# A change to a kernel

A Trainium2 kernel in Tile for eight cores. Each change is traced through the code before it is run; then its result is given, and at the end why.

## The inputs

From the reference program:

~~~python
D_MODEL = 1024
BATCH = 1
SEQ = 512
DEPTH = 1
ML_HEADS = 4
ML_HEAD_DIM = 128
ML_WIDTH = ML_HEADS * ML_HEAD_DIM
ML_CHUNK = 64
CONV_WIDTH = 4
AT_HEADS = 8
AT_HEAD_DIM = 64
AT_WIDTH = AT_HEADS * AT_HEAD_DIM
MIX_WIDTH = ML_WIDTH + AT_WIDTH
MOBA_BLOCK = 256
MOBA_TOPK = 3
MOBA_QCHUNK = 64
EPS = 1e-6
PROJ_SIZES = (2 * ML_WIDTH, ML_WIDTH, ML_WIDTH, ML_WIDTH, ML_HEADS, ML_HEADS, AT_WIDTH, AT_WIDTH, AT_WIDTH, AT_WIDTH)
PROJ_WIDTH = 4 * ML_WIDTH + ML_WIDTH + 2 * ML_HEADS + 4 * AT_WIDTH
kernel_name = 'hybrid_mlstm_moba_alibi'
_drawn_inputs = setup_float32
def setup_float32(seed: int = 0) -> dict:
    key = jax.random.key(0)
    ks = jax.random.split(key, 12)
    f32 = jnp.float32
    x = jax.random.normal(ks[0], (BATCH, SEQ, D_MODEL), f32)
    norm_w = 1.0 + 0.05 * jax.random.normal(ks[1], (DEPTH, D_MODEL), f32)
    w_in = jax.random.normal(ks[2], (DEPTH, D_MODEL, PROJ_WIDTH), f32) * D_MODEL ** -0.5
    b_igate = 0.1 * jax.random.normal(ks[3], (DEPTH, ML_HEADS), f32)
    b_fgate = jnp.linspace(3.0, 6.0, ML_HEADS, dtype=f32)[None, :] + 0.1 * jax.random.normal(ks[4], (DEPTH, ML_HEADS), f32)
    conv_w = jax.random.normal(ks[5], (DEPTH, CONV_WIDTH, 2 * ML_WIDTH), f32) * CONV_WIDTH ** -0.5
    conv_b = 0.02 * jax.random.normal(ks[6], (DEPTH, 2 * ML_WIDTH), f32)
    mlstm_norm_w = 1.0 + 0.05 * jax.random.normal(ks[7], (DEPTH, ML_WIDTH), f32)
    q_norm_w = 1.0 + 0.05 * jax.random.normal(ks[8], (DEPTH, AT_HEAD_DIM), f32)
    k_norm_w = 1.0 + 0.05 * jax.random.normal(ks[9], (DEPTH, AT_HEAD_DIM), f32)
    w_out = jax.random.normal(ks[10], (DEPTH, MIX_WIDTH, D_MODEL), f32) * MIX_WIDTH ** -0.5
    return {'x': x, 'norm_w': norm_w, 'w_in': w_in, 'b_igate': b_igate, 'b_fgate': b_fgate,
            'conv_w': conv_w, 'conv_b': conv_b, 'mlstm_norm_w': mlstm_norm_w,
            'q_norm_w': q_norm_w, 'k_norm_w': k_norm_w, 'w_out': w_out}
def setup_float32(seed=0):
    import zlib
    import numpy as np
    out = dict(_drawn_inputs(seed))
    spreads = {}
    factors = {'b_igate': 200.0, 'conv_b': 7.187, 'mlstm_norm_w': 3.007, 'q_norm_w': 8.0, 'k_norm_w': 8.0}
    for name, (base, spread) in spreads.items():
        noise = np.random.default_rng([zlib.crc32(name.encode()), seed]).standard_normal(out[name].shape)
        drawn = base * np.exp(spread * noise) if base else spread * noise
        out[name] = __import__('jax').numpy.asarray(drawn.astype(out[name].dtype))
    for name, factor in factors.items():
        out[name] = (out[name] * factor).astype(out[name].dtype)
    return out
def setup_inputs():
    return {k: jnp.asarray(v).astype(jnp.bfloat16) for k, v in setup_float32(0).items()}
~~~

## The kernel

This version passes the check below.

~~~python
import concourse.bass as bass
from concourse import mybir
from concourse.replica_groups import get_cc_xor_peer_info
BF = mybir.dt.bfloat16
F32 = mybir.dt.float32
OP = mybir.AluOpType
AF = mybir.ActivationFunctionType
ET = mybir.EngineType
NEG = -1e30
EPS = 1e-6
LNEXP = "natural_log_exp_and_others"
EXPTANH = "exp_and_others"
def input_shard_spec():
    return {}
def _bc(col, n):
    return col.unsqueeze(2).broadcast_to([128, col.shape[1], n])
class _Arm:
    def __init__(self, tc, sb, ps, C, ins, pid):
        self.tc, self.nc, self.sb, self.psp, self.C, self.ins, self.pid = tc, tc.nc, sb, ps, C, ins, pid
    def ps(self, shape, dt, name):
        return self.psp.tile(shape, dt, name=name, tag="b", bufs=6)
    def t(self, shape, dt, name):
        return self.sb.tile(shape, dt, name=name)
    def warm(self, n, w=512):
        for _ in range(n):
            self.nc.tensor.matmul(self.C["pw"][:, 0:w], self.C["ones"][:], self.C["wz"][:, 0:w], start=True, stop=True)
    def cols(self, rows, n, name):
        nc = self.nc
        pv = self.ps([128, n], BF, "p" + name)
        nc.tensor.transpose(pv[:], rows[0:n, :], self.C["ident"][0:n, 0:n])
        c = self.t([128, n], F32, name)
        nc.vector.tensor_copy(c[:], pv[:])
        return c
    def front(self):
        nc, C, xt = self.nc, self.C, self.C["xt"]
        xT = self.xT = self.t([128, 8, 512], BF, "xT")
        ss = self.ss = self.t([128, 4], F32, "ss")
        ja = self.t([128, 1024], BF, "ja")
        jd = self.t([128, 1024], BF, "jd")
        self.warm(5)
        nw = self.cols(C["rows"], 8, "nwc")
        def square(i, eng):
            if eng == 0:
                nc.scalar.activation(ja[:], xt[:, i, :], AF.Square, accum_out=ss[:, i:i + 1])
            else:
                nc.vector.tensor_tensor_reduce(jd[:], xt[:, i, :], xt[:, i, :], 1.0, 0.0, OP.mult, OP.add, ss[:, i:i + 1])
        square(0, 0)
        square(1, 1)
        for hf in range(2):
            pts = [self.ps([128, 4, 256], BF, f"pt{hf}{b}") for b in range(2)]
            for u in range(2):
                for k in range(8):
                    nc.tensor.transpose(pts[k % 2][:, k // 2, u * 128:(u + 1) * 128], xt[:, 2 * hf + u, k * 128:(k + 1) * 128], C["ident"][:])
            for k in range(8):
                dst, src = xT[:, k, hf * 256:(hf + 1) * 256], pts[k % 2][:, k // 2, :]
                if k % 2 == 0:
                    nc.scalar.mul(dst, src, nw[:, k:k + 1])
                else:
                    nc.vector.tensor_scalar_mul(dst, src, nw[:, k:k + 1])
        self.warm(6)
        square(2, 0)
        square(3, 1)
        L = self.t([128, 4], F32, "L")
        rs = self.rs = self.t([128, 4], F32, "rs")
        nc.scalar.activation(L[:], ss[:], AF.Ln, bias=C["eps"][:], scale=1.0 / 1024)
        nc.scalar.activation(rs[:], L[:], AF.Exp, scale=-0.5)
    def halve(self):
        hrs = self.t([128, 4], F32, "hrs")
        self.nc.gpsimd.tensor_scalar_mul(hrs[:], self.rs[:], 0.5)
        return hrs
    def arm(self, sb, pid):
        self.sb, self.pid = sb, pid
        return self
    def proj_cm(self, w, name, mid=None, at=1):
        p = self.ps([128, 512], F32, name)
        for k in range(8):
            self.nc.tensor.matmul(p[:], w[:, k, :], self.xT[:, k, :], start=(k == 0), stop=(k == 7))
            if mid and k == at:
                mid()
        return p
    def proj_tm(self, w, i, n, name):
        p = self.ps([128, n], F32, name)
        for k in range(8):
            self.nc.tensor.matmul(p[:], self.xT[:, k, i * 128:(i + 1) * 128], w[:, k, :], start=(k == 0), stop=(k == 7))
        return p
    def finish(self, y, i, scale, eng):
        nc = self.nc
        pt = self.ps([128, 128], BF, "pty")
        nc.tensor.transpose(pt[:], y, self.C["ident"][:])
        dst = self.C["send"][:, i // 2, i % 2, :, :]
        src = pt[:].unsqueeze(1).broadcast_to([128, 4, 128])
        if eng == 0:
            nc.scalar.mul(dst, src, scale)
        else:
            nc.vector.tensor_scalar_mul(dst, src, scale)
def _mlstm(A, load_wout):
    tc, nc, C, ins, pid = A.tc, A.nc, A.C, A.ins, A.pid
    w_in = ins["w_in"]
    def sect(off):
        return w_in[0, :, bass.ds(pid * 128 + off, 128)].rearrange("(k p) c -> p k c", p=128)
    wv = A.t([128, 8, 136], BF, "wv")
    wq = A.t([128, 8, 128], BF, "wq")
    wk = A.t([128, 8, 128], BF, "wk")
    woz = A.t([128, 8, 256], BF, "woz")
    cb = A.t([1, 2, 128], BF, "cb")
    gb = A.t([128, 8], BF, "gb")
    rows = A.t([16, 128], BF, "rowsm")
    nc.sync.dma_start(out=wv[:, :, 128:136], in_=w_in[0, :, 2560:2568].rearrange("(k p) c -> p k c", p=128))
    nc.sync.dma_start(out=wv[:, :, 0:128], in_=sect(1024))
    nc.sync.dma_start(out=gb[:, 0:4], in_=ins["b_igate"][0:1, :].broadcast_to([128, 4]))
    nc.sync.dma_start(out=gb[:, 4:8], in_=ins["b_fgate"][0:1, :].broadcast_to([128, 4]))
    nc.sync.dma_start(out=rows[0:4, :], in_=ins["conv_w"][0, :, bass.ds(pid * 128, 128)])
    nc.sync.dma_start(out=rows[4:8, :], in_=ins["conv_w"][0, :, bass.ds(pid * 128 + 512, 128)])
    nc.sync.dma_start(out=wq[:], in_=sect(0))
    nc.sync.dma_start(out=rows[8:9, :], in_=ins["mlstm_norm_w"][0:1, bass.ds(pid * 128, 128)])
    nc.sync.dma_start(out=cb[:], in_=ins["conv_b"][0:1, :].rearrange("o (h c) -> o h c", h=2)[:, :, bass.ds(pid * 128, 128)])
    nc.sync.dma_start(out=wk[:], in_=sect(512))
    nc.sync.dma_start(out=woz[:, :, 0:128], in_=sect(1536))
    nc.sync.dma_start(out=woz[:, :, 128:256], in_=sect(2048))
    load_wout(0, pid)
    ident, ones, identF, onesF, trilF, zer = (C[n] for n in ("ident", "ones", "identF", "onesF", "trilF", "zer"))
    idb = identF[:].unsqueeze(1).broadcast_to([128, 4, 128])
    vb = A.t([128, 4, 129], BF, "vb")
    nc.gpsimd.memset(vb[:, :, 128:129], 1.0)
    xps = [A.t([128, 516], BF, f"xp{n}") for n in range(2)]
    for n in range(2):
        nc.gpsimd.memset(xps[n][:, 0:4], 0.0)
    rs = A.rs
    hrs = A.halve()
    wq4 = A.t([128, 1], F32, "wq4")
    dg = A.t([128, 8, 128], BF, "dg")
    g = A.t([128, 2, 4], F32, "g")
    gbd = gb[:].rearrange("p (a b) -> p a b", a=2)[:, :, bass.ds(pid, 1)].rearrange("p a b -> p (a b)")
    for i in range(4):
        pv = A.proj_tm(wv, i, 136, "pvt")
        if i == 0:
            dgR = A.t([128, 4, 128], F32, "dgR")
            nc.vector.tensor_mul(dgR[:], idb, _bc(rs[:], 128))
        gd = pv[:, 128:136].rearrange("p (a b) -> p a b", a=2)[:, :, bass.ds(pid, 1)].rearrange("p a b -> p (a b)")
        nc.vector.scalar_tensor_tensor(g[:, :, i], gd, rs[:, i:i + 1], gbd, OP.mult, OP.add)
        nc.scalar.mul(vb[:, i, 0:128], pv[:, 0:128], rs[:, i:i + 1])
        if i == 3:
            cols = A.cols(rows, 9, "mc")
            for n in range(8):
                nc.gpsimd.tensor_scalar_mul(dg[:, n, :], ident[:], cols[:, n:n + 1])
            nc.gpsimd.tensor_scalar_mul(wq4[:], cols[:, 8:9], 0.25)
    gi, gf = g[:, 0, :], g[:, 1, :]
    nf = A.t([128, 4], F32, "nf")
    nc.vector.scalar_tensor_tensor(nf[:], gf, -1.0, gf, OP.mult, OP.max)
    nc.scalar.activation(nf[:], nf[:], AF.Exp, scale=-1.0)
    nc.scalar.activation(nf[:], nf[:], AF.Ln, bias=1.0)
    lf = A.t([128, 4], F32, "lf")
    nc.vector.scalar_tensor_tensor(lf[:], gf, 0.0, nf[:], OP.min, OP.subtract)
    lc = A.t([128, 4], F32, "lc")
    nc.vector.tensor_tensor_scan(lc[:], lf[:], zer[:, 0:4], 0.0, OP.add, OP.add)
    pR = A.ps([128, 512], F32, "pR")
    nc.tensor.matmul(pR[:], onesF[:], dgR[:].rearrange("p a b -> p (a b)"), start=True, stop=True)
    rsb = A.t([128, 512], F32, "rsb")
    nc.scalar.copy(rsb[:], pR[:])
    nc.scalar.preload_act_table_set(EXPTANH)
    bc = A.t([128, 4], F32, "bc")
    ac = A.t([128, 4], F32, "ac")
    dgA = A.t([128, 4, 128], F32, "dgA")
    def cumsum():
        pb = A.ps([128, 4], F32, "pb")
        nc.tensor.matmul(pb[:], trilF[:], lf[:], start=True, stop=False)
        nc.tensor.matmul(pb[:], onesF[:], lc[:], start=False, stop=True)
        nc.vector.tensor_copy(bc[:], pb[:])
        nc.vector.tensor_sub(ac[:], gi, bc[:])
        nc.vector.tensor_mul(dgA[:], idb, _bc(ac[:], 128))
    pq = A.proj_cm(wq, "pq", mid=cumsum)
    nc.vector.tensor_mul(xps[0][:, 4:516], pq[:], rsb[:])
    pA = A.ps([128, 512], F32, "pA")
    nc.tensor.matmul(pA[:], onesF[:], dgA[:].rearrange("p a b -> p (a b)"), start=True, stop=True)
    M = A.t([128, 512], F32, "M")
    nc.vector.tensor_tensor_scan(M[:], pA[:], zer[:], 0.0, OP.max, OP.max)
    pk = A.proj_cm(wk, "pk")
    W = [A.t([128, 512 - 128 * j], F32, f"W{j}") for j in range(4)]
    def weights(j):
        nc.scalar.activation(W[j][:], M[:, 128 * j:512], AF.Exp, bias=ac[:, j:j + 1], scale=-1.0)
        nc.gpsimd.affine_select(W[j][:, 0:128], W[j][:, 0:128], pattern=[[1, 128]], compare_op=OP.is_ge, fill=0.0, base=0, channel_multiplier=-1)
    def conv(n):
        pc = A.ps([128, 512], F32, f"pc{n}")
        nc.tensor.matmul(pc[:], cb[:, n, :], C["orow"][:], start=True, stop=False)
        for t in range(4):
            nc.tensor.matmul(pc[:], dg[:, 4 * n + t, :], xps[n][:, 1 + t:513 + t], start=False, stop=(t == 3))
        e = A.t([128, 512], F32, f"e{n}")
        nc.scalar.activation(e[:], pc[:], AF.Tanh, scale=0.5)
        s = A.t([128, 512], BF, f"s{n}")
        nc.vector.scalar_tensor_tensor(s[:], e[:], 1.0, pc[:], OP.add, OP.mult)
        return s
    weights(0)
    nc.vector.tensor_mul(xps[1][:, 4:516], pk[:], rsb[:])
    E = A.t([128, 4], F32, "E")
    mj = A.t([128, 128], F32, "mj")
    for i in range(4):
        nc.vector.tensor_tensor_reduce(mj[:], M[:, i * 128:(i + 1) * 128], identF[:], 1.0, 0.0, OP.mult, OP.add, E[:, i:i + 1])
    nc.vector.tensor_add(E[:], E[:], bc[:])
    qT = conv(0)
    nc.scalar.activation(E[:], E[:], AF.Exp, scale=-1.0)
    nc.gpsimd.tensor_scalar_min(E[:], E[:], 1e18)
    th = A.t([128, 4, 256], F32, "th")
    zs = A.t([128, 4, 128], F32, "zs")
    hs = A.t([128, 4, 128], F32, "hs")
    def gates(i):
        p = A.proj_tm(woz, i, 256, "poz")
        nc.scalar.activation(th[:, i, :], p[:], AF.Tanh, scale=hrs[:, i:i + 1])
        nc.vector.scalar_tensor_tensor(zs[:, i, :], th[:, i, 128:256], 1.0, p[:, 128:256], OP.add, OP.mult)
        nc.gpsimd.tensor_scalar_mul(zs[:, i, :], zs[:, i, :], rs[:, i:i + 1])
    gates(0)
    weights(1)
    kT = conv(1)
    gates(1)
    weights(2)
    gates(2)
    gates(3)
    nc.scalar.preload_act_table_set(LNEXP)
    weights(3)
    P, pS = [], []
    def score(j):
        n = 512 - 128 * j
        p = A.ps([128, 512], F32, f"pS{j}")
        nc.tensor.matmul(p[:, 0:n], kT[:, 128 * j:128 * j + 128], qT[:, 128 * j:512], start=True, stop=True)
        pS.append(p)
        P.append(A.t([128, n], BF, f"P{j}"))
    def decay(j, a, b):
        nc.vector.scalar_tensor_tensor(P[j][:, a:b], pS[j][:, a:b], 0.25 * 128 ** -0.5, W[j][:, a:b], OP.mult, OP.mult)
    pns = []
    def context(h):
        pn = A.ps([128, 2, 129], F32, f"pn{h}")
        for i in range(2 * h, 2 * h + 2):
            for j in range(i + 1):
                nc.tensor.matmul(pn[:, i % 2, :], P[j][:, 128 * (i - j):128 * (i - j) + 128], vb[:, j, :], start=(j == 0), stop=(j == i))
        pns.append(pn)
    def head(h):
        d = A.t([128, 2], F32, f"dn{h}")
        s = A.t([128, 2], F32, f"s2{h}")
        r = A.t([128, 2], F32, f"r{h}")
        sl = slice(2 * h, 2 * h + 2)
        den = pns[h][:, :, 128:129].rearrange("p a b -> p (a b)")
        nc.vector.scalar_tensor_tensor(hs[:, sl, :], th[:, sl, 0:128], 1.0, pns[h][:, :, 0:128], OP.add, OP.mult)
        nc.vector.scalar_tensor_tensor(d[:], den, -1.0, E[:, sl], OP.mult, OP.max)
        nc.vector.tensor_max(d[:], d[:], den)
        nc.vector.scalar_tensor_tensor(d[:], d[:], EPS, d[:], OP.mult, OP.mult)
        for u in range(2):
            sq = A.t([128, 128], F32, f"sq{h}{u}")
            nc.scalar.activation(sq[:], hs[:, 2 * h + u, :], AF.Square, scale=512 ** -0.5, accum_out=s[:, u:u + 1])
        for u in range(2):
            nc.scalar.activation(r[:, u:u + 1], s[:, u:u + 1], AF.Ln, bias=d[:, u:u + 1])
        nc.scalar.activation(r[:], r[:], AF.Exp, scale=-0.5)
        return r
    def gated(h):
        sl = slice(2 * h, 2 * h + 2)
        nc.vector.tensor_mul(hs[:, sl, :], hs[:, sl, :], zs[:, sl, :])
    def out(h, r):
        for u in range(2):
            i = 2 * h + u
            y = A.t([128, 128], BF, f"y{i}")
            if u == 0:
                nc.vector.tensor_scalar_mul(y[:], hs[:, i, :], r[:, u:u + 1])
            else:
                nc.scalar.mul(y[:], hs[:, i, :], r[:, u:u + 1])
            A.finish(y[:], i, wq4[:], 1 - u)
    score(0)
    score(1)
    score(2)
    score(3)
    decay(0, 0, 256)
    decay(1, 0, 384)
    context(0)
    decay(0, 256, 512)
    decay(2, 0, 256)
    decay(3, 0, 128)
    context(1)
    A.warm(4)
    r0 = head(0)
    gated(0)
    out(0, r0)
    A.post(0)
    A.warm(4)
    r1 = head(1)
    gated(1)
    out(1, r1)
def _attn(A, load_wout):
    tc, nc, C, ins, pid = A.tc, A.nc, A.C, A.ins, A.pid
    w_in = ins["w_in"]
    def sect(off):
        return w_in[0, :, bass.ds(pid * 128 + (off - 512), 128)].rearrange("(k p) c -> p k c", p=128)
    wt = {n: A.t([128, 8, 128], BF, "aw" + n) for n in "qk"}
    wvz = A.t([128, 8, 256], BF, "awvz")
    rows = A.t([2, 128], BF, "rowsa")
    nc.sync.dma_start(out=wt["q"][:], in_=sect(2568))
    nc.sync.dma_start(out=wt["k"][:], in_=sect(3080))
    for u in range(2):
        nc.sync.dma_start(out=rows[0:1, u * 64:u * 64 + 64], in_=ins["q_norm_w"][0:1, :])
        nc.sync.dma_start(out=rows[1:2, u * 64:u * 64 + 64], in_=ins["k_norm_w"][0:1, :])
    nc.sync.dma_start(out=wvz[:, :, 0:128], in_=sect(3592))
    nc.sync.dma_start(out=wvz[:, :, 128:256], in_=sect(4104))
    load_wout(1, pid - 4)
    ident, ones = C["ident"], C["ones"]
    slope = A.t([128, 8], F32, "slope")
    for hd in range(8):
        nc.gpsimd.memset(slope[:, hd:hd + 1], 2.0 ** -(hd + 1))
    sl = slope[:, bass.ds(pid * 2 - 8, 2)]
    half = A.t([128, 2], F32, "half")
    nc.gpsimd.memset(half[:], 0.0)
    nc.gpsimd.memset(half[0:64, 0:1], 1.0)
    nc.gpsimd.memset(half[64:128, 1:2], 1.0)
    blk = A.t([128, 128], BF, "blk")
    nc.gpsimd.memset(blk[:], 0.0)
    nc.gpsimd.memset(blk[0:64, 0:64], 1.0 / 64)
    nc.gpsimd.memset(blk[64:128, 64:128], 1.0 / 64)
    va = A.t([128, 4, 2, 65], BF, "va")
    nc.gpsimd.memset(va[:, :, :, 64:65], 1.0)
    kr = A.t([128, 512], F32, "kr")
    nc.gpsimd.iota(kr[:], pattern=[[1, 512]], base=0, channel_multiplier=0, allow_small_or_imprecise_dtypes=True)
    kc = A.t([128, 4], F32, "kc")
    nc.gpsimd.iota(kc[:], pattern=[[128, 4]], base=0, channel_multiplier=1, allow_small_or_imprecise_dtypes=True)
    sls = A.t([128, 2], F32, "sls")
    nc.gpsimd.tensor_copy(sls[:], sl)
    al, bk = [], []
    for hd in range(2):
        a = A.t([128, 512], F32, f"al{hd}")
        nc.gpsimd.tensor_scalar_mul(a[:], kr[:], sls[:, hd:hd + 1])
        al.append(a)
        b = A.t([128, 4], F32, f"bk{hd}")
        nc.gpsimd.tensor_scalar_mul(b[:], kc[:], sls[:, hd:hd + 1])
        bk.append(b)
    rs = A.rs
    hrs = A.halve()
    em = A.t([128, 4], F32, "em")
    nc.vector.tensor_scalar(em[:], A.ss[:], EPS / 1024, EPS * EPS, OP.mult, OP.add)
    dE = A.t([128, 4, 128], BF, "dE")
    for i in range(4):
        nc.vector.tensor_scalar_mul(dE[:, i, :], ident[:], em[:, i:i + 1])
    qz = A.t([128, 2, 512], BF, "qz")
    kT = A.t([128, 512], BF, "kTa")
    zs = []
    def square(n, p):
        s = A.t([128, 512], BF, "sq" + n)
        nc.scalar.activation(s[:], p[:], AF.Square)
        return s
    def rnorm(n, s):
        pss = A.ps([128, 512], F32, "pss" + n)
        nc.tensor.matmul(pss[:], ones[:], dE[:].rearrange("p a b -> p (a b)"), start=True, stop=False)
        nc.tensor.matmul(pss[:], blk[:], s[:], start=False, stop=True)
        r = A.t([128, 512], F32, "r" + n)
        nc.scalar.activation(r[:], pss[:], AF.Ln)
        nc.scalar.activation(r[:], r[:], AF.Exp, scale=-0.5)
        return r
    def value(i):
        p = A.proj_tm(wvz, i, 256, "apv")
        nc.vector.tensor_scalar_mul(va[:, i, :, 0:64], p[:, 0:128].rearrange("p (a b) -> p a b", a=2), rs[:, i:i + 1])
        t = A.t([128, 128], F32, f"ath{i}")
        z = A.t([128, 128], F32, f"azs{i}")
        def gate():
            nc.scalar.activation(t[:], p[:, 128:256], AF.Tanh, scale=hrs[:, i:i + 1])
            nc.vector.scalar_tensor_tensor(z[:], t[:], 1.0, p[:, 128:256], OP.add, OP.mult)
            nc.gpsimd.tensor_scalar_mul(z[:], z[:], hrs[:, i:i + 1])
        zs.append(z)
        return gate
    pq = A.proj_cm(wt["q"], "apq")
    sq = square("q", pq)
    cols = A.cols(rows, 2, "ac2")
    wc = A.t([128, 1], F32, "wc")
    nc.gpsimd.tensor_scalar(wc[:], cols[:, 0:1], cols[:, 1:2], 0.125, OP.mult, OP.mult)
    nc.gpsimd.tensor_scalar_mul(half[:], half[:], wc[:])
    pk = A.proj_cm(wt["k"], "apk")
    sk = square("k", pk)
    mx = A.t([128, 2, 4], F32, "mx")
    dm = A.t([128, 2, 4, 128], BF, "dm")
    junk2 = A.t([128, 512], BF, "junk2")
    Ps = {}
    def rowmax(hd, i):
        n = 128 * (i + 1)
        pS = A.ps([128, 512], F32, "pSa")
        nc.tensor.matmul(pS[:, 0:n], qz[:, hd, 128 * i:n], kT[:, 0:n], start=True, stop=False)
        nc.tensor.matmul(pS[:, n - 128:n], ident[:], C["maskQ"][:], start=False, stop=True)
        nc.vector.tensor_tensor_reduce(junk2[:, 0:n], pS[:, 0:n], al[hd][:, 0:n], 1.0, -3e38, OP.add, OP.max, mx[:, hd, i:i + 1])
    def diag(hd):
        for i in range(4):
            nc.vector.tensor_scalar(dm[:, hd, i, :], ident[:], mx[:, hd, i:i + 1], -1.0, OP.mult, OP.mult)
    rq = rnorm("q", sq)
    g0 = value(0)
    for hd in range(2):
        nc.vector.scalar_tensor_tensor(qz[:, hd, :], pq[:], half[:, hd:hd + 1], rq[:], OP.mult, OP.mult)
    rk = rnorm("k", sk)
    nc.vector.tensor_mul(kT[:], pk[:], rk[:])
    nc.scalar.preload_act_table_set(EXPTANH)
    g1 = value(1)
    g0()
    rowmax(0, 0)
    rowmax(0, 1)
    g1()
    rowmax(0, 2)
    rowmax(0, 3)
    diag(0)
    value(2)()
    rowmax(1, 0)
    rowmax(1, 1)
    rowmax(1, 2)
    rowmax(1, 3)
    diag(1)
    def probs(hd, j):
        n = 512 - 128 * j
        pT = A.ps([128, 512], F32, "pTa")
        nc.tensor.matmul(pT[:, 0:n], kT[:, 128 * j:128 * j + 128], qz[:, hd, 128 * j:512], start=True, stop=False)
        nc.tensor.matmul(pT[:, 0:128], ident[:], C["maskT"][:], start=False, stop=False)
        nc.tensor.matmul(pT[:, 0:n], ones[:], dm[:, hd, j:4, :].rearrange("p a b -> p (a b)"), start=False, stop=True)
        pe = A.t([128, n], BF, f"pe{hd}{j}")
        nc.scalar.activation(pe[:], pT[:, 0:n], AF.Exp, bias=bk[hd][:, j:j + 1])
        Ps[hd, j] = pe
    def context(i):
        po = A.ps([128, 2, 65], F32, "apo")
        for hd in range(2):
            for j in range(i + 1):
                nc.tensor.matmul(po[:, hd, :], Ps[hd, j][:, 128 * (i - j):128 * (i - j) + 128], va[:, j, hd, :], start=(j == 0), stop=(j == i))
        rc = A.t([128, 2], F32, f"rc{i}")
        nc.vector.reciprocal(rc[:], po[:, :, 64:65].rearrange("p a b -> p (a b)"))
        y = A.t([128, 128], BF, f"ay{i}")
        for hd in range(2):
            nc.vector.scalar_tensor_tensor(y[:, hd * 64:hd * 64 + 64], po[:, hd, 0:64], rc[:, hd:hd + 1], zs[i][:, hd * 64:hd * 64 + 64], OP.mult, OP.mult)
        return y
    def leave(i, y):
        A.finish(y[:], i, 1.0, 1)
    probs(0, 0)
    probs(0, 1)
    value(3)()
    probs(1, 0)
    probs(1, 1)
    probs(0, 2)
    y0 = context(0)
    probs(0, 3)
    y1 = context(1)
    leave(0, y0)
    probs(1, 2)
    leave(1, y1)
    A.post(0)
    probs(1, 3)
    y2 = context(2)
    y3 = context(3)
    leave(2, y2)
    leave(3, y3)
    A.warm(6)
def kernel(tc, ins, outs):
    nc = tc.nc
    x, out = ins["x"], outs[0]
    grp = [list(range(8))]
    engines = {ET.PE, ET.Activation, ET.DVE, ET.Pool}
    with tc.sbuf_pool(name="main", bufs=1) as pool, tc.psum_pool(name="pf", bufs=1) as pfp, tc.psum_pool(name="pm", bufs=1) as pm:
        C = {}
        xt = C["xt"] = pool.tile([128, 4, 1024], BF, name="xt")
        for i in range(4):
            nc.sync.dma_start(out=xt[:, i, :], in_=x[0, i * 128:(i + 1) * 128, :])
        rows = C["rows"] = pool.tile([8, 128], BF, name="rows")
        nc.scalar.dma_start(out=rows[:], in_=ins["norm_w"][0, :].rearrange("(r c) -> r c", c=128))
        nc.scalar.preload_act_table_set(LNEXP)
        pid = nc.partition_id()
        send = C["send"] = pool.tile([128, 2, 2, 4, 128], BF, name="send")
        recv = pool.tile([128, 2, 8, 128], BF, name="recv")
        res = pool.tile([128, 2, 256], BF, name="res")
        full = pool.tile([128, 2, 2, 4, 256], BF, name="full")
        xres = pool.tile([128, 2, 256], BF, name="xres")
        wout = pool.tile([128, 8, 256], BF, name="wout")
        pf = [pfp.tile([128, 512], F32, name=f"pf{u}") for u in range(2)]
        C["pw"] = pf[1]
        def const(name, shape, dt):
            C[name] = pool.tile(shape, dt, name=name)
            return C[name]
        ones = const("ones", [128, 128], BF)
        nc.vector.memset(ones[:], 1.0)
        wz = const("wz", [128, 512], BF)
        nc.vector.memset(wz[:], 0.0)
        onesF = const("onesF", [128, 128], F32)
        nc.vector.memset(onesF[:], 1.0)
        identF = const("identF", [128, 128], F32)
        nc.gpsimd.affine_select(identF[:], onesF[:], pattern=[[1, 128]], compare_op=OP.is_equal, fill=0.0, base=0, channel_multiplier=-1)
        zer = const("zer", [128, 512], F32)
        nc.vector.memset(zer[:], 0.0)
        eps = const("eps", [128, 1], F32)
        nc.vector.memset(eps[:], EPS)
        ident = const("ident", [128, 128], BF)
        nc.vector.tensor_copy(ident[:], identF[:])
        orow = const("orow", [1, 512], BF)
        nc.vector.memset(orow[:], 1.0)
        trilF = const("trilF", [128, 128], F32)
        nc.gpsimd.affine_select(trilF[:], zer[:, 0:128], pattern=[[1, 128]], compare_op=OP.is_ge, fill=-1.0, base=0, channel_multiplier=-1)
        maskT = const("maskT", [128, 128], BF)
        nc.gpsimd.affine_select(maskT[:], zer[:, 0:128], pattern=[[1, 128]], compare_op=OP.is_ge, fill=NEG, base=0, channel_multiplier=-1)
        maskQ = const("maskQ", [128, 128], BF)
        nc.gpsimd.affine_select(maskQ[:], zer[:, 0:128], pattern=[[-1, 128]], compare_op=OP.is_ge, fill=NEG, base=0, channel_multiplier=1)
        def load_wout(t, q):
            nc.sync.dma_start(out=wout[:], in_=ins["w_out"][0, :, bass.ds(q * 256, 256)].rearrange("(r p) c -> p r c", p=128))
            xv = xt[:].rearrange("p (h t) c -> t p h c", t=2)
            nc.gpsimd.tensor_copy(xres[:], xv[t][:, :, bass.ds(q * 256, 256)])
        with tc.collective(replica_groups=grp, shared_outs=[recv[:, 0], recv[:, 1], full[:]], sems=4) as cc:
            s_y, s_o = cc.sems[0:2], cc.sems[2:4]
            def post(h):
                return cc.remote_dma_broadcast_einops(recv[:, h], send[:, h].rearrange("p t q c -> p (t q) c"), remote_sem=s_y[h], rearrange="R p S c -> S p R c")
            with tc.manual_schedule(engines=engines):
                A = _Arm(tc, pool, pm, C, ins, pid)
                A.post = post
                A.front()
            with tc.If(pid < 4) as cmp:
                with tc.sbuf_pool(name="sm", bufs=1) as sb:
                    with tc.manual_schedule(engines=engines):
                        _mlstm(A.arm(sb, nc.s_assert_within(pid, 0, 3)), load_wout)
            with cmp.Else():
                with tc.sbuf_pool(name="sa", bufs=1) as sb:
                    with tc.manual_schedule(engines=engines):
                        _attn(A.arm(sb, nc.s_assert_within(pid, 4, 7)), load_wout)
            inc = post(1)
            with tc.manual_schedule(engines=engines):
                for h in range(2):
                    nc.tensor.matmul(pf[h][:, 0:256], ident[:], xres[:, h, :], start=True, stop=False)
                    cc.wait_inc(s_y[h], inc, acquire=[recv[:, h]])
                    for r in range(8):
                        nc.tensor.matmul(pf[h][:, 0:256], recv[:, h, r, :], wout[:, r, :], start=False, stop=(r == 7))
                    if h == 0:
                        nc.vector.tensor_copy(res[:, h, :], pf[h][:, 0:256])
                    else:
                        nc.scalar.copy(res[:, h, :], pf[h][:, 0:256])
                    for arm in tc.SwitchCoreId([ET.Pool], n=128):
                        rank = arm.logical % 8
                        to = get_cc_xor_peer_info(arm.logical, rank)
                        mask, n = 0, 0
                        for b in range(16):
                            if to.peer_dma_mask >> b & 1 and n < 8:
                                mask, n = mask | 1 << b, n + 1
                        assert n == 8
                        cc.remote_dma(full[:, h, rank // 4, rank % 4, :], res[:, h, :], remote_sem=s_o[h], pid=to.peer_pid, routing_id=to.peer_routing_id, dma_engine_mask=mask)
            ov = out[0, :, :].rearrange("(h t p) c -> h p t c", p=128, h=2)
            with tc.If(pid == 0):
                for h in range(2):
                    cc.wait_inc(s_o[h], 64, acquire=[full[:, h]])
                    nc.sync.dma_start(out=ov[h], in_=full[:, h].rearrange("p t q c -> p t (q c)"))
~~~

## The check

Each version is built for the chip and then run in the instruction-level simulator with its race detector on. The run must end, and the outputs must be finite and agree with the reference within bounds. A version can fail by a data race, a semaphore race, a deadlock, NaN or inf, wrong values, a read of memory that it has not written, or a refusal by the build. The simulator fills memory that was never written with NaN and refuses most reads of bytes that still belong to an earlier tile. Tile gives a tile its slot at its first write; tiles of one tag take their slots in the order in which the code first writes them, while other ready work may be reordered; a deadlock over slots is found when the kernel is built.

## Change 1, to the kernel above

~~~diff
--- before.py
+++ after.py
@@ -207,15 +207,6 @@
         nc.scalar.activation(th[:, i, :], p[:], AF.Tanh, scale=hrs[:, i:i + 1])
         nc.vector.scalar_tensor_tensor(zs[:, i, :], th[:, i, 128:256], 1.0, p[:, 128:256], OP.add, OP.mult)
         nc.gpsimd.tensor_scalar_mul(zs[:, i, :], zs[:, i, :], rs[:, i:i + 1])
-    gates(0)
-    weights(1)
-    kT = conv(1)
-    gates(1)
-    weights(2)
-    gates(2)
-    gates(3)
-    nc.scalar.preload_act_table_set(LNEXP)
-    weights(3)
     P, pS = [], []
     def score(j):
         n = 512 - 128 * j
@@ -234,14 +225,16 @@
         pns.append(pn)
     def head(h):
         d = A.t([128, 2], F32, f"dn{h}")
-        s = A.t([128, 2], F32, f"s2{h}")
-        r = A.t([128, 2], F32, f"r{h}")
         sl = slice(2 * h, 2 * h + 2)
         den = pns[h][:, :, 128:129].rearrange("p a b -> p (a b)")
         nc.vector.scalar_tensor_tensor(hs[:, sl, :], th[:, sl, 0:128], 1.0, pns[h][:, :, 0:128], OP.add, OP.mult)
         nc.vector.scalar_tensor_tensor(d[:], den, -1.0, E[:, sl], OP.mult, OP.max)
         nc.vector.tensor_max(d[:], d[:], den)
         nc.vector.scalar_tensor_tensor(d[:], d[:], EPS, d[:], OP.mult, OP.mult)
+        return d
+    def norm(h, d):
+        s = A.t([128, 2], F32, f"s2{h}")
+        r = A.t([128, 2], F32, f"r{h}")
         for u in range(2):
             sq = A.t([128, 128], F32, f"sq{h}{u}")
             nc.scalar.activation(sq[:], hs[:, 2 * h + u, :], AF.Square, scale=512 ** -0.5, accum_out=s[:, u:u + 1])
@@ -249,38 +242,58 @@
             nc.scalar.activation(r[:, u:u + 1], s[:, u:u + 1], AF.Ln, bias=d[:, u:u + 1])
         nc.scalar.activation(r[:], r[:], AF.Exp, scale=-0.5)
         return r
+    gz = A.t([128, 4, 128], F32, "gz")
     def gated(h):
         sl = slice(2 * h, 2 * h + 2)
-        nc.vector.tensor_mul(hs[:, sl, :], hs[:, sl, :], zs[:, sl, :])
-    def out(h, r):
+        nc.vector.tensor_mul(gz[:, sl, :], hs[:, sl, :], zs[:, sl, :])
+    def rows_out(h, r):
+        ys = []
         for u in range(2):
             i = 2 * h + u
             y = A.t([128, 128], BF, f"y{i}")
             if u == 0:
-                nc.vector.tensor_scalar_mul(y[:], hs[:, i, :], r[:, u:u + 1])
+                nc.vector.tensor_scalar_mul(y[:], gz[:, i, :], r[:, u:u + 1])
             else:
-                nc.scalar.mul(y[:], hs[:, i, :], r[:, u:u + 1])
-            A.finish(y[:], i, wq4[:], 1 - u)
+                nc.scalar.mul(y[:], gz[:, i, :], r[:, u:u + 1])
+            ys.append(y)
+        return ys
+    def leave(h, ys):
+        for u in range(2):
+            A.finish(ys[u][:], 2 * h + u, wq4[:], 1 - u)
+        A.post(h)
+    gates(0)
+    weights(1)
+    kT = conv(1)
+    gates(1)
+    weights(2)
+    gates(2)
+    weights(3)
+    A.first()
     score(0)
     score(1)
+    decay(0, 0, 256)
+    decay(1, 0, 384)
+    decay(0, 256, 512)
+    gates(3)
+    nc.scalar.preload_act_table_set(LNEXP)
     score(2)
     score(3)
-    decay(0, 0, 256)
-    decay(1, 0, 384)
-    context(0)
-    decay(0, 256, 512)
     decay(2, 0, 256)
     decay(3, 0, 128)
+    context(0)
     context(1)
     A.warm(4)
-    r0 = head(0)
+    d0 = head(0)
+    r0 = norm(0, d0)
     gated(0)
-    out(0, r0)
-    A.post(0)
+    d1 = head(1)
+    ys0 = rows_out(0, r0)
+    r1 = norm(1, d1)
+    gated(1)
+    leave(0, ys0)
+    ys1 = rows_out(1, r1)
     A.warm(4)
-    r1 = head(1)
-    gated(1)
-    out(1, r1)
+    leave(1, ys1)
 def _attn(A, load_wout):
     tc, nc, C, ins, pid = A.tc, A.nc, A.C, A.ins, A.pid
     w_in = ins["w_in"]
@@ -401,6 +414,7 @@
     rowmax(1, 2)
     rowmax(1, 3)
     diag(1)
+    A.first()
     def probs(hd, j):
         n = 512 - 128 * j
         pT = A.ps([128, 512], F32, "pTa")
@@ -441,6 +455,7 @@
     y3 = context(3)
     leave(2, y2)
     leave(3, y3)
+    A.post(1)
     A.warm(6)
 def kernel(tc, ins, outs):
     nc = tc.nc
@@ -493,13 +508,17 @@
             nc.sync.dma_start(out=wout[:], in_=ins["w_out"][0, :, bass.ds(q * 256, 256)].rearrange("(r p) c -> p r c", p=128))
             xv = xt[:].rearrange("p (h t) c -> t p h c", t=2)
             nc.gpsimd.tensor_copy(xres[:], xv[t][:, :, bass.ds(q * 256, 256)])
-        with tc.collective(replica_groups=grp, shared_outs=[recv[:, 0], recv[:, 1], full[:]], sems=4) as cc:
-            s_y, s_o = cc.sems[0:2], cc.sems[2:4]
+        probe = pool.tile([128, 8, 8], BF, name="probe")
+        with tc.collective(replica_groups=grp, shared_outs=[recv[:, 0], recv[:, 1], full[:], probe[:]], sems=5) as cc:
+            s_y, s_o, s_p = cc.sems[0:2], cc.sems[2:4], cc.sems[4:5]
+            def first():
+                cc.remote_dma_broadcast_einops(probe[:], wz[:, 0:8], remote_sem=s_p[0], repeat="R p c -> S p R c")
             def post(h):
-                return cc.remote_dma_broadcast_einops(recv[:, h], send[:, h].rearrange("p t q c -> p (t q) c"), remote_sem=s_y[h], rearrange="R p S c -> S p R c")
+                inc = cc.remote_dma_broadcast_einops(recv[:, h], send[:, h].rearrange("p t q c -> p (t q) c"), remote_sem=s_y[h], rearrange="R p S c -> S p R c")
+                assert inc == 16
             with tc.manual_schedule(engines=engines):
                 A = _Arm(tc, pool, pm, C, ins, pid)
-                A.post = post
+                A.post, A.first = post, first
                 A.front()
             with tc.If(pid < 4) as cmp:
                 with tc.sbuf_pool(name="sm", bufs=1) as sb:
@@ -509,11 +528,10 @@
                 with tc.sbuf_pool(name="sa", bufs=1) as sb:
                     with tc.manual_schedule(engines=engines):
                         _attn(A.arm(sb, nc.s_assert_within(pid, 4, 7)), load_wout)
-            inc = post(1)
             with tc.manual_schedule(engines=engines):
                 for h in range(2):
                     nc.tensor.matmul(pf[h][:, 0:256], ident[:], xres[:, h, :], start=True, stop=False)
-                    cc.wait_inc(s_y[h], inc, acquire=[recv[:, h]])
+                    cc.wait_inc(s_y[h], 16, acquire=[recv[:, h]])
                     for r in range(8):
                         nc.tensor.matmul(pf[h][:, 0:256], recv[:, h, r, :], wout[:, r, :], start=False, stop=(r == 7))
                     if h == 0:
@@ -529,6 +547,7 @@
                                 mask, n = mask | 1 << b, n + 1
                         assert n == 8
                         cc.remote_dma(full[:, h, rank // 4, rank % 4, :], res[:, h, :], remote_sem=s_o[h], pid=to.peer_pid, routing_id=to.peer_routing_id, dma_engine_mask=mask)
+            cc.wait_inc(s_p[0], 16, acquire=[probe[:]])
             ov = out[0, :, :].rearrange("(h t p) c -> h p t c", p=128, h=2)
             with tc.If(pid == 0):
                 for h in range(2):
~~~

### Trace

1. The hunks in order.
- `_mlstm`, first hunk: the block `gates(0)` … `weights(3)` leaves its place. It touches PSUM tag "b" (`poz`, `pc1`), `th`, `zs` and `W`.
- `head` is split into `head` (returns `d`) and `norm` (`s`, `r`). `gated` writes a new `gz` [128,4,128] F32, 2 KiB. `out` becomes `rows_out` plus `leave`, and `leave` posts.
- The call sequence is rewritten: the moved block returns, `gates(3)` and the LNEXP preload go behind the early decays, and both contexts go behind all decays.
- `_attn`: `A.first()` is added after `diag(1)`, and `A.post(1)` after the last `leave`.
- `kernel`: `probe` [128,8,8] BF (128 B), a fifth semaphore, `first`, and `post` with `assert inc == 16`. The common `post(1)` goes, the wait takes a literal 16, and a final wait on `s_p` is added.

2. Are definitions and calls still in order? `P, pS = [], []` and the functions precede every call. `kT = conv(1)` is bound in `_mlstm` before `score(0)` runs, and `score` reads it as a closure variable. `gates(0)` to `gates(2)` still come after `th`, `zs` and `hs` are allocated. `weights(3)` precedes `decay(3, 0, 128)`. Every name is bound by the time it is used.

3. Do the decays cover what the contexts read? P0 is written 0:256 and 256:512, P1 0:384, P2 0:256, P3 0:128, which are the full widths 512, 384, 256, 128. The first trip, i=0, reads P0[0:128]. i=1 reads P0[128:256] and P1[0:128]. i=3 reads P0[384:512], P1[256:384], P2[128:256], P3[0:128]. All were written earlier in program order, so no unwritten byte is read. Value columns `vb[:, j, :]` come from the first loop and its memset.

4. Can six slots of tag "b" lock up? First writes from there are poz2, pS0, pS1, poz3, pS2, pS3, pn0, pn1, and four pty.
- pn0 takes poz2's slot. Its readers are the Tanh on ACT and the stt on DVE in `gates(2)`, both ahead of anything that needs pn0.
- pn1 takes pS1's slot, whose last reader is `decay(1, 0, 384)`, ahead of `gates(3)`.
- The pty tiles take the slots of pS0 (`decay(0, 256, 512)`), poz3 (`gates(3)`), pS2 and pS3 (their decays).
No releasing reader waits for the tile that needs its slot. Two banks for `pf` plus six make eight, as before.

5. Does the split tail form a cycle between engines? DVE runs head 0, gated 0, head 1, y0, gated 1, finish 0, then y2 and finish 2. ACT runs norm 0, y1, norm 1, finish 1, y3, finish 3. y1 needs r0 and gz, both earlier. Norm 1 needs hs half 1 and d1 from head 1, which stands before y0 on DVE. Finish 0 needs a transpose of y0 on PE, and PE has only contexts and warm matmuls before it. Every edge runs forward.

6. Does hs or gz race? Formerly `gated` overwrote hs after the squares read it. Now the squares read hs and `nc.vector.tensor_mul(gz[:, sl, :], hs[:, sl, :], zs[:, sl, :])` writes another tile. Half h of gz is written before `rows_out(h, …)` reads it. zs is finished by Pool's multiply in `gates(i)` for all four i before `gated`; Tile draws the cross-engine wait. The values equal the old ones: norm reads ungated hs in both versions, and y = hs·zs·r.

7. Are the ACT tables right? `weights(3)` is Exp under EXPTANH. The last Tanh is in `gates(3)`, followed by `preload_act_table_set(LNEXP)`. Next on ACT come Square, Ln and Exp in `norm`. The Trainium skill's page "ScalarE: Activation LUTs" says Exp and Ln share the natural_log_exp set and cheap functions are in every set. No Tanh follows the switch.

8. Are PSUM groups or banks disturbed? pn{h} holds two groups in one bank, and the second `start` clears only bits, with group i already finished. The skill's PSUM page says bits are cleared, not data, and that matmuls complete in program order. DVE's head reads follow both groups of that tile. pS2 and pS3 are separate bank tiles from pS0 and pS1, so early decays meet no score write in their bank.

9. Who now sends `send[:, 1]`? In the mLSTM arm `leave(1, ys1)` calls finish for i = 2 and 3, both of which write `send[:, 1]`, and then `A.post(1)`. In the attention arm `leave(2, y2)`, `leave(3, y3)` precede `A.post(1)`. `leave(0, ys0)` posts half 0, and the attention arm's existing `A.post(0)` stays after its leaves 0 and 1. Each core posts each half exactly once, and the removed common `inc = post(1)` is not left over as a duplicate.

10. Is 16 the full count for `s_y`? For `s_o`, eight senders with eight mask bits give the 64 already waited for, one increment per engine. A broadcast over 16 engines to eight destinations leaves two per destination, and eight senders give 16. The code that computes `inc` is not printed, but that count fits the literal, and the assertion would expose a mismatch at build. A wait for 16 then needs every sender, so no partial count meets it.

11. Is the new broadcast well formed? The source `wz[:, 0:8]` is p c = [128,8]. The destination `probe[:]` is p R c = [128,8,8]. "R p c -> S p R c" gives each sender its own column R at each receiver. wz is memset once by DVE before, then only read, so the send races with no write. Eight senders write disjoint 16-byte columns. `probe` is in `shared_outs`, like recv. The `repeat` argument's implementation is not printed.

12. Can `s_p` hang or race? Both arms call `A.first()`, so eight sends occur. By step 10's arithmetic the receiver gets 16, the amount waited for. `cc.wait_inc(s_p[0], 16, acquire=[probe[:]])` stands after both arms and after the remote sends of the loop, so no core holds back its own `first` by waiting. No other transfer increments `s_p`. Nobody reads `probe`, and its zeros reach no output.

13. Does `first` block Pool ahead of something peers need? In the mLSTM arm, Pool's later work is the multiply in `gates(3)` and the posts. In attention it is the gate multiply of `value(3)` and the posts. Readiness for the collective belongs to its entry, outside the arms; its emission is not printed. No peer's `first` depends on another core's `first` having landed.

14. Weighing: slots, decays, tables, posts and counts all close. The riskiest new access is the remote write into `probe`, closed by its place in `shared_outs` and the final wait for 16. The remaining doubt is the unseen count and the argument form of the repeat broadcast. The forecast is that the version will pass.

Verdict before the run: it passes the check (chance of passing: 84 in 100).

### Result

The version passed the check.

## Why change 1 passed

A near version failed with a semaphore race:

~~~text
concourse.bass_interp.WorkerRaceCondition: Worker process crashed during simulation: 3 (exit code 1), 4 (exit code 1), 5 (exit code 1), 6 (exit code 1), 7 (exit code 1), 8 (exit code 1)
Worker 3 raised bass_rust.SemaphoreRace: Pool (I-2108) clears semaphore 105:collective_4_88 from 8 to 0 but is not ordered after these increments of it, which may then land after it:
core 3 (I-467) (incremented it to 2)
core 0 (I-467) (incremented it to 4)
core 2 (I-467) (incremented it to 6)
core 1 (I-467) (incremented it to 8)
(The other workers' errors are in this exception's `raised`, and on stderr.)
~~~

From that version to this one:

~~~diff
--- before.py
+++ after.py
@@ -269,5 +269,5 @@
     gates(2)
     weights(3)
-    A.first(0)
+    A.first()
     score(0)
     score(1)
@@ -415,5 +415,5 @@
     rowmax(1, 3)
     diag(1)
-    A.first(1)
+    A.first()
     def probs(hd, j):
         n = 512 - 128 * j
@@ -509,9 +509,9 @@
             xv = xt[:].rearrange("p (h t) c -> t p h c", t=2)
             nc.gpsimd.tensor_copy(xres[:], xv[t][:, :, bass.ds(q * 256, 256)])
-        probe = pool.tile([128, 2, 8, 8], BF, name="probe")
-        with tc.collective(replica_groups=grp, shared_outs=[recv[:, 0], recv[:, 1], full[:], probe[:]], sems=6) as cc:
-            s_y, s_o, s_p = cc.sems[0:2], cc.sems[2:4], cc.sems[4:6]
-            def first(n):
-                cc.remote_dma_broadcast_einops(probe[:, n], wz[:, 0:8], remote_sem=s_p[n], repeat="R p c -> S p R c")
+        probe = pool.tile([128, 8, 8], BF, name="probe")
+        with tc.collective(replica_groups=grp, shared_outs=[recv[:, 0], recv[:, 1], full[:], probe[:]], sems=5) as cc:
+            s_y, s_o, s_p = cc.sems[0:2], cc.sems[2:4], cc.sems[4:5]
+            def first():
+                cc.remote_dma_broadcast_einops(probe[:], wz[:, 0:8], remote_sem=s_p[0], repeat="R p c -> S p R c")
             def post(h):
                 inc = cc.remote_dma_broadcast_einops(recv[:, h], send[:, h].rearrange("p t q c -> p (t q) c"), remote_sem=s_y[h], rearrange="R p S c -> S p R c")
@@ -548,4 +548,5 @@
                         assert n == 8
                         cc.remote_dma(full[:, h, rank // 4, rank % 4, :], res[:, h, :], remote_sem=s_o[h], pid=to.peer_pid, routing_id=to.peer_routing_id, dma_engine_mask=mask)
+            cc.wait_inc(s_p[0], 16, acquire=[probe[:]])
             ov = out[0, :, :].rearrange("(h t p) c -> h p t c", p=128, h=2)
             with tc.If(pid == 0):
~~~

The weak point is the new semaphore, not the new bytes. `first` pushes zeros into `probe`, and nobody reads it, so no data dependence makes any instruction wait for the increments. The line that keeps it right is `cc.wait_inc(s_p[0], 16, acquire=[probe[:]])`. By default that line executes nothing where it stands and holds no engine; later accesses to `probe` on this core would wait, and none follows. It announces a count of 16, and every announced count is waited for at the end of the kernel. All eight senders, at 2 each, are therefore in before the semaphore is cleared.

The near version had `s_p = cc.sems[4:6]` with `A.first(0)` and `A.first(1)`, and no `wait_inc` on either. Semaphore 105 received 2, 4, 6, 8 from cores 3, 0, 2 and 1, which is `s_p[0]`, since only `A.first(0)` is sent by cores 0 to 3 alone, and Pool I-2108 cleared it "from 8 to 0". The increments had landed in that run, but nothing ordered the clear after them, and the detector reports that either way. Merging to one semaphore makes the total 16; the announcement supplies the order. One semaphore without the announcement was not run. The message names the missing order, and the end-of-kernel wait for announced counts is what supplies it.

On a chip. No chip run of this version is shown, and a pass in the simulator leaves that open.

The trace in hindsight. The forecast was right. Step 12 decided it: both arms send, eight sends give 16, and the wait asks for 16. It tested for a hang and for other incrementers, but never named the clear at the end, which is what the near version tripped over. Its reason that no core holds back its own `first`, namely that the wait stands after both arms and the sends, is right, though the line itself holds no engine: later accesses to `probe` would wait, and both calls of `first` stand before it. Step 14's "closed by its place in `shared_outs` and the final wait for 16" credits too much: the near version also listed `probe[:]` in `shared_outs` and failed, so that place does not order the clear; the announced count does. Step 10's two per sender was inferred from unprinted code; the message's 2, 4, 6, 8 confirms it for the push into `probe`. Step 11 left the `repeat` argument open and step 10 the literal 16; the pass settles both for the build and simulator.

To carry over. To carry over: when a change adds a remote push whose landing bytes nobody reads, check that its semaphore's full count is announced with `cc.wait_inc`, because the end of the kernel waits for every announced count, and that wait is what orders the final clear after the peers' increments.
